# A change to a kernel

A Trainium2 kernel in raw Bass for eight cores. Each change is traced through the code before it is run; then its result is given, and at the end why.

## The inputs

From the reference program:

~~~python
D_MODEL = 1024
BATCH = 1
SEQ = 256
DEPTH = 1
MIX_WIDTH = D_MODEL
FOURIER_WIDTH = D_MODEL // 4
FOURIER_GROUPS = 4
FOURIER_GROUP_DIM = FOURIER_WIDTH // FOURIER_GROUPS
ATTN_WIDTH = MIX_WIDTH - FOURIER_WIDTH
HEAD_DIM = 64
ATTN_HEADS = ATTN_WIDTH // HEAD_DIM
IN_PROJ_WIDTH = FOURIER_WIDTH + 3 * ATTN_WIDTH
DILATED_BRANCHES = ((128, 1), (512, 4), (2048, 16))
Q_BLOCK = 128
ROPE_THETA = 10000.0
NEG_INF = -1e30
PEER_N_KEYS = 128
PEER_N_EXPERTS = PEER_N_KEYS * PEER_N_KEYS
PEER_HEADS = 8
PEER_KEY_DIM = 128
PEER_HALF = PEER_KEY_DIM // 2
PEER_TOPK = 16
TOKEN_CHUNK = 128
LN_EPS = 1e-5
DEEPNORM_ALPHA = (2.0 * DEPTH) ** 0.25
DEEPNORM_BETA = (8.0 * DEPTH) ** -0.25
kernel_name = "hymba_fnet_longnet_peer_encoder"
_drawn_inputs = setup_inputs
def setup_inputs(seed: int = 0) -> dict:
    key = jax.random.key(seed)
    ks = jax.random.split(key, 18)
    d = D_MODEL
    x = _normal(ks[0], (BATCH, SEQ, d), 1.0)
    c = _normal(ks[1], (BATCH, d), 1.0)
    positions = (jnp.arange(SEQ, dtype=jnp.int32)[None, :]
                 + jax.random.randint(ks[2], (BATCH, 1), 0, 1024, dtype=jnp.int32))
    w_ada = _normal(ks[3], (DEPTH, d, 6 * d), 0.2 * d ** -0.5)
    b_ada = _normal(ks[4], (DEPTH, 6 * d), 0.01)
    w_in = _normal(ks[5], (DEPTH, d, IN_PROJ_WIDTH), d ** -0.5)
    b_in = _normal(ks[6], (DEPTH, IN_PROJ_WIDTH), 0.01)
    w_fourier = _normal(ks[7], (DEPTH, FOURIER_GROUPS, FOURIER_GROUP_DIM, FOURIER_GROUP_DIM), FOURIER_GROUP_DIM ** -0.5)
    w_out = _normal(ks[8], (DEPTH, MIX_WIDTH, d), DEEPNORM_BETA * MIX_WIDTH ** -0.5)
    b_out = _normal(ks[9], (DEPTH, d), 0.01)
    ln1_gain = 1.0 + _normal(ks[10], (DEPTH, d), 0.02)
    ln1_bias = _normal(ks[11], (DEPTH, d), 0.02)
    w_peer_q = _normal(ks[12], (DEPTH, d, PEER_HEADS * PEER_KEY_DIM), d ** -0.5)
    peer_subkeys = _normal(ks[13], (DEPTH, PEER_HEADS, 2, PEER_N_KEYS, PEER_HALF), PEER_HALF ** -0.5)
    peer_u = _normal(ks[14], (DEPTH, PEER_N_EXPERTS, d), d ** -0.5)
    peer_v = _normal(ks[15], (DEPTH, PEER_N_EXPERTS, d), DEEPNORM_BETA)
    ln2_gain = 1.0 + _normal(ks[16], (DEPTH, d), 0.02)
    ln2_bias = _normal(ks[17], (DEPTH, d), 0.02)
    return {"x": x, "c": c, "positions": positions,
            "w_ada": w_ada, "b_ada": b_ada, "w_in": w_in, "b_in": b_in,
            "w_fourier": w_fourier, "w_out": w_out, "b_out": b_out,
            "ln1_gain": ln1_gain, "ln1_bias": ln1_bias,
            "w_peer_q": w_peer_q, "peer_subkeys": peer_subkeys,
            "peer_u": peer_u, "peer_v": peer_v,
            "ln2_gain": ln2_gain, "ln2_bias": ln2_bias}
def setup_inputs(seed=0):
    import zlib
    import numpy as np
    out = dict(_drawn_inputs(seed))
    spreads = {}
    factors = {'b_in': 3.024, 'ln2_gain': 2.86, 'ln2_bias': 2.874}
    for name, (base, spread) in spreads.items():
        noise = np.random.default_rng([zlib.crc32(name.encode()), seed]).standard_normal(out[name].shape)
        drawn = base * np.exp(spread * noise) if base else spread * noise
        out[name] = __import__('jax').numpy.asarray(drawn.astype(out[name].dtype))
    for name, factor in factors.items():
        out[name] = (out[name] * factor).astype(out[name].dtype)
    return out
~~~

## The kernel

This version passes the check below. Parts that the changes do not touch are left out, as marked.

~~~python
import math
import numpy as np
import concourse.bass as bass
from concourse import mybir
from contextlib import ExitStack
NCORES = 8
D, S = 1024, 256
KD = D // 128
OWN = S // NCORES
NJ = 128 // OWN
QC = D // NJ
FW, AW, NH, HD = 256, 768, 12, 64
NI = NH // NJ
NEXP, NK, PH, TOPK = 16384, 128, 8, 16
ALPHA = 2.0 ** 0.25
EPS = 1e-5
HEAD = [[2 * j, (8, 10, 9, 11)[j], 2 * j + 1] for j in range(NJ)]
WK, WV, WQ, WF, WEND = 0, AW, 2 * AW, 3 * AW, 3 * AW + FW
PITCH = 4096 + 256
WIN_PITCH, X_PITCH = 2 * WEND + 256, 2 * D + 256
T_MASK, T_SEQ, T_SUM, T_FREQ, T_IOTA, T_END = 0, 64, 192, 256, 288, 304
R_GAIN1, R_BIAS1, R_GAIN2, R_BIAS2, R_END = (n * QC for n in range(5))
R_GATE1, R_BOUT, R_GATE2, R_SPREAD = (n * QC for n in range(4))
R_OPEN_END = R_SPREAD + 128
M_C, M_SCALE1, M_SHIFT1, M_SCALE2, M_SHIFT2, M_VALUE, M_END = 0, 8, 16, 24, 32, 40, 46
K_TABLE, K_WF, K_CHAN, K_SMALL, K_POS, K_END = 0, 304, 432, 560, 608, 616
SLOTS = 9
GATHERS = 2 * TOPK
IDS_AT = (0, 1, 8, 16, 17, 24)
LATE = 2
SPLIT, HALF = 3, QC // 2
KEEP = {**{n: (512, 512) for n in range(GATHERS - 8, GATHERS - 3)}, GATHERS - 3: (512,)}
KEEP_LAST = 256
LOW_DVE = 512
def peer_encoder(nc, x, pack, rows, open_rows, in_bias, ada1, win, wmid, skt,
                 peer_uv, out):
    f32, f32r, i32, u32 = mybir.dt.float32, mybir.dt.float32r, mybir.dt.int32, mybir.dt.uint32
    ALU, ACT, AX = mybir.AluOpType, mybir.ActivationFunctionType, mybir.AxisListType
    with ExitStack() as ctx:
        base = (nc.sbuf_base + 63) // 64 * 64
        top = [0]
        def at(name, word, n, dt=f32):
            return nc.alloc_sbuf_tensor_at(name, [128, n], dt, offset=base + 4 * word)
        def new(name, n, dt=f32):
            top[0] += (n + 7) // 8 * 8
            return at(name, top[0] - (n + 7) // 8 * 8, n, dt)
        def sem(name):
            return ctx.enter_context(nc.semaphore(name))
        SLOT = [9216 * (n // 2) + 4096 * (n % 2) for n in range(8)]
        top[0] = 36864
        piece = [at(f"slot{n}", SLOT[n], 4096 + 1024 * (n % 2)) for n in range(8)]
        experts = at("experts", SLOT[4], SLOTS * 2 * D)
        STAGE = SLOT[7]
        rows4 = at("rows4", STAGE, R_END + NI * HD)
        bias_row = at("bias_row", STAGE + 1216, AW + FW)
        win_hi = [at(f"win_hi{q}", SLOT[2 * q], 2 * 2 * AW, f32r) for q in range(4)]
        win_lo = [at(f"win_lo{q}", SLOT[2 * q + 1], 2 * WEND, f32r) for q in range(4)]
        R1, R2, R3 = top[0], top[0] + 2048, top[0] + 4096
        top[0] += 6144
        hn = at("hn", R1, 2048)
        keys = at("keys", R1, 2 * AW)
        skT = at("skT", R1, PH * NK)
        hnT = at("hnT", R2, KD * S)
        keyT = at("keyT", R2, 6 * S)
        hT_hi = at("hT_hi", R3, KD * S, f32r)
        hT_lo = at("hT_lo", R2, KD * S, f32r)
        vals = at("vals", R3, 2 * AW)
        h2x = at("h2x", R3, KD * 128)
        prob, probT = new("prob", NI * S), new("probT", NI * S)
        wsel = at("wsel", top[0] - 2 * NI * S, GATHERS * OWN)
        mod2 = at("mod2", top[0] - 2 * NI * S, 2 * QC)
        acc, rope_w = at("acc", top[0] - 2 * NI * S, 512), at("rope_w", top[0] - 2 * NI * S + 512, 192)
        rowq, row_open = new("rowq", R_END), new("row_open", R_OPEN_END)
        xqs, x1, gate1, gate2, tq, hq = (new(n, QC) for n in ("xqs", "x1", "gate1", "gate2", "tq", "hq"))
        ht = at("ht", top[0] - 5 * QC, 2 * 2 * S)
        qr = at("qr", top[0] - 5 * QC, 2 * NI * HD)
        gtn, gt = new("gtn", KD * 64), new("gt", KD * 64)
        cands = at("cands", top[0] - 512, 512)
        mixT, h2T, qpT = new("mixT", KD * OWN), new("h2T", KD * OWN), new("qpT", 2 * 128)
        wcs_mask = new("wcs_mask", 512)
        wcs, mask = wcs_mask[:, 0:256], wcs_mask[:, 256:512]
        ident_t, same_t, group_t = new("ident", 128), new("same", 128), new("group", NJ)
        qz = new("qz", NH * OWN)
        packed = new("packed", K_END)
        const, smalls = packed[:, K_TABLE:K_TABLE + T_END], packed[:, K_SMALL:K_SMALL + M_END]
        wf, chans = packed[:, K_WF:K_WF + 128], packed[:, K_CHAN:K_CHAN + 128]
        poss = packed[:, K_POS:K_POS + 3].bitcast(i32)
        ones = new("ones", 128)
        csil, csilr = new("csil", 8), new("csilr", KD * OWN)
        modc, modc2 = new("modc", 16), new("modc2", 16)
        posf = new("posf", 3)
        rope_t = new("rope_t", 96)
        rope_cs = new("rope_cs", 192)
        stat, stat4 = new("stat", 16), new("stat4", 12 * NJ)
        eps = new("eps", 2)
        smax, ssum = new("smax", 6), new("ssum", 6)
        zt = new("zt", 128)
        subx = at("subx", R2, 512)
        candx = at("candx", R2 + 512, 256)
        onehot = at("onehot", R2 + 768, 256)
        cand8 = at("cand8", R2 + 1024, 64)
        sv, tv = new("sv", 64), new("tv", 32)
        si, tpos = new("si", 64, u32), new("tpos", 32, u32)
        sif, places = new("sif", 64), new("places", 16, u32)
        key_id, ids, lead = new("key_id", 16), new("ids", 32, i32), new("lead", 2)
        late_ids = new("late_ids", 3 * LATE, i32)
        gate, gsum, dots, act_w = new("gate", 32), new("gsum", 4), new("dots", 32), new("act_w", 32)
        assert base + 4 * top[0] <= 229376, top[0]
        PS = ctx.enter_context(nc.psum_tensor("PS", [128, 4096], f32))
        SCORE, PROBT = (7, 2, 5), (4, 1, 3)
        FLIP = (2, 5, 6, 7)
        SUB = ((0, 6), (1, 7))
        def bank(n, a=0, b=512):
            return PS[:, 512 * n + a:512 * n + b]
        group4 = group_t[:, :]
        stat_own, stat_quads = (a.rearrange("p (j b) -> p j b", j=NJ) for a in (stat4[:, 0:6 * NJ], bank(5, 0, 6 * NJ)))
        halves_own = stat4[:, :].rearrange("p (j b) -> p j b", j=NJ)
        halves_quads = bank(5, 0, 12 * NJ)
        ident = ident_t[:, :]
        maskT = const[:, T_MASK:T_MASK + 64].rearrange("p (t n) -> p t n", t=2)
        seq = const[:, T_SEQ:T_SEQ + 128].rearrange("p (t n) -> p t n", t=2)
        seq_sum = const[:, T_SUM:T_SUM + 64]
        same_token = same_t[:, :]
        sel4 = row_open[0:4, R_SPREAD:R_OPEN_END]
        own = same_t[:, 0:OWN]
        freq = const[:, T_FREQ:T_FREQ + 32]
        iota16 = const[:, T_IOTA:T_IOTA + 16]
        hn3 = hn[:, :].rearrange("p (t d) -> p t d", t=2)
        hnT3 = hnT[:, :].rearrange("p (k t) -> p k t", k=KD)
        ht4 = ht[:, :].rearrange("p (b k t) -> p b k t", b=2, k=2)
        hT_hi3 = hT_hi[:, :].rearrange("p (k t) -> p k t", k=KD)
        hT_lo3 = hT_lo[:, :].rearrange("p (k t) -> p k t", k=KD)
        hi3 = [w[:, :].rearrange("p (k n) -> p k n", k=2) for w in win_hi]
        lo3 = [w[:, :].rearrange("p (k n) -> p k n", k=2) for w in win_lo]
        gtn3 = gtn[:, :].rearrange("p (k n) -> p k n", k=KD)
        gt3 = gt[:, :].rearrange("p (k n) -> p k n", k=KD)
        csilr3 = csilr[:, :].rearrange("p (k t) -> p k t", k=KD)
        keys3 = keys[:, :].rearrange("p (t n) -> p t n", t=2)
        keyT3 = keyT[:, :].rearrange("p (n t) -> p n t", n=6)
        vals3 = vals[:, :].rearrange("p (t n) -> p t n", t=2)
        prob3 = prob[:, :].rearrange("p (i k) -> p i k", i=NI)
        probT4 = probT[:, :].rearrange("p (i k q) -> p i k q", i=NI, k=2)
        mixT3 = mixT[:, :].rearrange("p (k t) -> p k t", k=KD)
        h2T4 = h2T[:, :].rearrange("p (b j t) -> p b j t", b=2, j=NJ)
        qz3 = qz[:, :].rearrange("p (i n) -> p i n", i=NI)
        wcs4 = wcs.rearrange("p (n c m) -> p n c m", n=2, c=2)
        skT3 = skT[:, :].rearrange("p (h k) -> p h k", h=PH)
        rope_cs4 = rope_cs[:, :].rearrange("p (a t f) -> p a t f", a=2, t=3)
        rope_w4 = rope_w[:, :].rearrange("p (a t f) -> p a t f", a=2, t=3)
        wsel3 = wsel[:, :].rearrange("p (n t) -> p n t", n=GATHERS)
        def row(n):
            return rowq[:, n:n + QC]
        def expert(n):
            return experts[:, 2 * D * (n % SLOTS):2 * D * (n % SLOTS + 1)]
        def expert_u(n):
            return expert(n)[:, 0:D]
        def expert_v(n):
            return expert(n)[:, D:2 * D]
        def expert_in(eng, n):
            eng.wait_ge(in_expert[n % SLOTS], 16 * (n // SLOTS + 1))
        ADA, WIN = [0, 2, 4, 6], [1, 3, 5, 7]
        OUT, GATE1, SCALE2, SHIFT2, GATE2, PEERQ = 8, 10, 12, 14, 16, 18
        ada3 = [piece[n][:, :].rearrange("p (k n) -> p k n", k=KD) for n in ADA]
        win3 = [piece[n][:, :].rearrange("p (k n) -> p k n", k=2) for n in WIN]
        def mid3(n):
            return piece[n % 8][:, 0:4096].rearrange("p (k n) -> p k n", k=4)
        pe_xq, xq_ok = sem("pe_xq"), sem("xq_ok")
        in_x, in_pack, in_rows, in_open = sem("in_x"), sem("in_pack"), sem("in_rows"), sem("in_open")
        ones_pool, ident_ok, same_ok = sem("ones_pool"), sem("ident_ok"), sem("same_ok")
        in_sk, in_bias_row = sem("in_sk"), sem("in_bias_row")
        in_piece = [sem(f"in_piece{n}") for n in range(20)]
        in_half = [sem(f"in_half{n}") for n in range(5)]
        in_expert = [sem(f"in_expert{n}") for n in range(SLOTS)]
        in_late_v = [[sem(f"in_late_v{n}_{h}") for n in range(LATE)] for h in range(2)]
        stored = sem("stored")
        ones_ok, qz_zero, csil_ok, csilr_ok = sem("ones_ok"), sem("qz_zero"), sem("csil_ok"), sem("csilr_ok")
        pe_rows, rows_ok, hn_ok, pe_hnT, hnT_ok = (
            sem("pe_rows"), sem("rows_ok"), sem("hn_ok"), sem("pe_hnT"), sem("hnT_ok"))
        pe_gt, gtn_ok, pe_wcs, wcs_ok = sem("pe_gt"), sem("gtn_ok"), sem("pe_wcs"), sem("wcs_ok")
        whi_ok, wlo_dve, wlo_pool, hth_ok, htl_ok = (
            sem("whi_ok"), sem("wlo_dve"), sem("wlo_pool"), sem("hth_ok"), sem("htl_ok"))
        var_ok, root_ok, ang_ok, sin_ok = sem("var_ok"), sem("root_ok"), sem("ang_ok"), sem("sin_ok")
        acc_ok, pe_mod, mod_ok, hT_dve, hT_act, gt_ok = (
            sem("acc_ok"), sem("pe_mod"), sem("mod_ok"), sem("hT_dve"), sem("hT_act"), sem("gt_ok"))
        pe_q, pe_k, pe_v, pe_win = sem("pe_q"), sem("pe_k"), sem("pe_v"), sem("pe_win")
        rope_q, rope_k, pe_qT, qz_ok, pe_kT, kT_dve, kT_act, v_ok, zt_ok = (
            sem("rope_q"), sem("rope_k"), sem("pe_qT"), sem("qz_ok"), sem("pe_kT"), sem("kT_dve"),
            sem("kT_act"), sem("v_ok"), sem("zt_ok"))
        pe_score, smax_ok, exp_ok, norm_ok, pe_pT, pT_ok = (
            sem("pe_score"), sem("smax_ok"), sem("exp_ok"), sem("norm_ok"), sem("pe_pT"), sem("pT_ok"))
        pe_av, pe_mixa, mixa_ok, mix_ok, pe_z = (
            sem("pe_av"), sem("pe_mixa"), sem("mixa_ok"), sem("mix_ok"), sem("pe_z"))
        pe_gate, pe_mod2, mod2_ok, pe_mod2T, modc2_ok = (
            sem("pe_gate"), sem("pe_mod2"), sem("mod2_ok"), sem("pe_mod2T"), sem("modc2_ok"))
        h2x_ok = sem("h2x_ok")
        ms_ok, pe_stats, hq_ok, pe_hqT, h2T_ok = (
            sem("ms_ok"), sem("pe_stats"), sem("hq_ok"), sem("pe_hqT"), sem("h2T_ok"))
        pe_q2, q2_ok, pe_qpT, qpT_ok, pe_sub, pe_hrep = (
            sem("pe_q2"), sem("q2_ok"), sem("pe_qpT"), sem("qpT_ok"), sem("pe_sub"), sem("pe_hrep"))
        ids_ok, late_ok, topv_ok, gexp_ok, dot_ok, gelu_ok, wsel_ok, pe_y = (
            sem("ids_ok"), sem("late_ok"), sem("topv_ok"), sem("gexp_ok"), sem("dot_ok"), sem("gelu_ok"), sem("wsel_ok"), sem("pe_y"))
        pe_late, final_ok = sem("pe_late"), sem("final_ok")
        dve_chain, topk_chain, pool_chain = sem("dve_chain"), sem("topk_chain"), sem("pool_chain")
        block = ctx.enter_context(nc.Block())
        @block.sync
        def _(sp):
            sp.dma_start(hn[0:32, :], x[0:32, 0:2 * D]).then_inc(in_x, 16)
            sp.dma_start(hn[32:128, :], x[32:128, 0:2 * D]).then_inc(in_x, 16)
            sp.dma_start(packed[:, :], pack).then_inc(in_pack, 16)
            for n in (*range(16), PEERQ, PEERQ + 1, GATE2, GATE2 + 1):
                slot = piece[n % 8]
                if n == 7:
                    sp.wait_ge(pe_wcs, 1)
                if n in (8, 10, 12, 14):
                    sp.wait_ge(pe_win, (n - 8) // 2 + 1)
                if n == PEERQ:
                    sp.wait_ge(pe_gate, 1)
                if n == GATE2:
                    sp.wait_ge(pe_z, 1)
                if n in ADA:
                    sp.dma_start(slot[:, :], ada1[n // 2, :, 0:4096]).then_inc(in_piece[n], 16)
                elif n in WIN:
                    sp.dma_start(slot[:, 0:WEND], win[n // 2, :, 0:WEND]).then_inc(in_half[n // 2], 16)
                    sp.dma_start(slot[:, WEND:], win[n // 2, :, WEND:2 * WEND]).then_inc(in_piece[n], 16)
                elif n == PEERQ + 1:
                    sp.dma_start(slot[:, 0:2048], wmid[n - 8, :, 0:2048]).then_inc(in_half[4], 16)
                    sp.dma_start(slot[:, 2048:4096], wmid[n - 8, :, 2048:4096]).then_inc(in_piece[n], 16)
                else:
                    sp.dma_start(slot[:, 0:4096], wmid[n - 8, :, 0:4096]).then_inc(in_piece[n], 16)
                if n == PEERQ + 1:
                    sp.wait_ge(pe_kT, 4)
                    sp.dma_start(skT[:, :], skt).then_inc(in_sk, 16)
            sp.wait_ge(final_ok, 1)
            sp.dma_start(out, hq[:, :]).then_inc(stored, 16)
            sp.wait_ge(stored, 16)
        @block.gpsimd
        def _(pool):
# ... lines 238 to 243 left out
            def link(ins):
                count[0] += 1
                ins.then_inc(pool_chain, 1)
                pool.wait_ge(pool_chain, count[0])
# ... lines 248 to 253 left out
            TURN = 2.0 * math.pi
# ... lines 255 to 257 left out
            ROUND = 12582912.0
# ... lines 259 to 271 left out
            for q in range(4):
                for kk in range(2):
                    pool.wait_ge(whi_ok, 2 * q + kk + 1)
                    c = slice(LOW_DVE, 2 * AW)
                    pool.tensor_tensor(lo3[q][:, kk, c], win3[q][:, kk, c], hi3[q][:, kk, c].bitcast(f32),
                                       ALU.subtract).then_inc(wlo_pool, 1)
            for n in range(GATHERS - LATE):
                if n in IDS_AT:
                    pool.wait_ge(ids_ok, IDS_AT.index(n) + 1)
                if n >= SLOTS:
                    pool.wait_ge(pe_y, n - SLOTS + 1)
                pool.indirect_dma_start(expert(n), None, peer_uv,
                                        bass.IndirectOffsetOnAxis(ap=ids[:, n:n + 1], axis=0))\
# ... lines 285 to 288 left out
            for i in range(LATE):
                n = GATHERS - LATE + i
                pool.wait_ge(pe_y, n - SLOTS + 1)
                pool.indirect_dma_start(expert_u(n), None, half_rows,
                                        bass.IndirectOffsetOnAxis(ap=late_ids[:, i:i + 1], axis=0))\
                    .then_inc(in_expert[n % SLOTS], 16)
            for h in range(2):
                for i in range(LATE):
                    c = (1 + h) * LATE + i
                    pool.indirect_dma_start(expert_v(GATHERS - LATE + i)[:, D // 2 * h:D // 2 * h + D // 2], None,
                                            quarter_rows,
                                            bass.IndirectOffsetOnAxis(ap=late_ids[:, c:c + 1], axis=0))\
                        .then_inc(in_late_v[h][i], 16)
        @block.scalar
        def _(act):
# ... lines 304 to 308 left out
            act.wait_ge(pe_xq, 1)
            act.activation(xqs[:, :], bank(5, 0, QC), ACT.Copy).then_inc(xq_ok, 1)
            roots = [0]
            def root():
                roots[0] += 1
                act.wait_ge(var_ok, roots[0])
                act.activation(stat[:, 14:15], stat[:, 13:14], ACT.Sqrt, bias=eps[:, 0:1]).then_inc(root_ok, 1)
            root()
            root()
            act.wait_ge(pe_rows, 1)
            act.activation(rowq[:, :], PS[:, 3072:3072 + R_END], ACT.Copy).then_inc(rows_ok, 1)
            for b in range(4):
                act.wait_ge(pe_hnT, b + 1)
                act.activation(hnT3[:, 2 * b:2 * b + 2, :], bank(FLIP[b]).rearrange("p (k t) -> p k t", k=2),
                               ACT.Copy).then_inc(hnT_ok, 1)
            act.wait_ge(pe_wcs, 1)
            act.activation(wcs_mask[:, :], bank(5), ACT.Copy).then_inc(wcs_ok, 1)
            def upper_weights(q, kk):
                act.wait_ge(acc_ok, q + 1)
                act.wait_ge(*((in_half[q], 16) if kk == 0 else (in_piece[WIN[q]], 16)))
                act.activation(hi3[q][:, kk, :], win3[q][:, kk, 0:2 * AW], ACT.Copy).then_inc(whi_ok, 1)
            for q in range(4):
                k = 2 * q + 1
# ... lines 332 to 339 left out
                act.wait_ge(hT_dve, q + 1)
                act.activation(hT_hi3[:, 2 * q:2 * q + 2, :], ht4[:, q % 2, :, :], ACT.Copy).then_inc(hth_ok, 1)
                if q == 0:
                    act.wait_ge(pe_gt, 1)
                    act.activation(gtn[:, :], bank(2), ACT.Copy).then_inc(gtn_ok, 1)
                upper_weights(q, 1)
                if q == 0:
# ... lines 347 to 349 left out
            act.wait_ge(qz_zero, 1)
            act.activation(qz3[0:64, 0, :], bank(7, 0, 128)[0:64, :], ACT.Copy)
            act.activation(qz3[64:128, 1, 64:128], bank(7, 64, 128)[64:128, :], ACT.Copy)
            act.activation(qz3[0:64, 1, 0:64], bank(7, 128, 192)[0:64, :], ACT.Copy)
            act.activation(qz3[64:128, 2, :], bank(7, 128, 256)[64:128, :], ACT.Copy).then_inc(qz_ok, 1)
            act.activation(eps[:, 1:2], eps[:, 0:1], ACT.Exp)
            act.wait_ge(pe_v, 1)
            for t in range(2):
                act.wait_ge(rope_k, t + 1)
                act.activation(vals3[:, t, :], PS[:, 1536 * t + AW:1536 * t + 2 * AW], ACT.Copy).then_inc(v_ok, 1)
            act.wait_ge(pe_win, 4)
            act.activation(zt[:, :], bank(6, 192, 320), ACT.Copy).then_inc(zt_ok, 1)
            act.wait_ge(pe_kT, 3)
            act.activation(keyT3[:, 2:4, :], bank(6).rearrange("p (n t) -> p n t", n=2), ACT.Copy).then_inc(kT_act, 1)
            for i in range(NI):
                act.wait_ge(smax_ok, i + 1)
                act.activation(prob3[:, i, :], prob3[:, i, :], ACT.Exp, bias=smax[:, 3 + i:4 + i],
                               accum_out=ssum[:, i:i + 1]).then_inc(exp_ok, 1)
            act.wait_ge(pe_mixa, 1)
            act.activation(mixT3[:, 0:2, :], bank(6, 0, 64).rearrange("p (k t) -> p k t", k=2), ACT.Copy)\
                .then_inc(mixa_ok, 1)
            for i in range(NI):
                act.wait_ge(pe_pT, i + 1)
                act.activation(probT4[:, i, :, :], bank(PROBT[i], 0, S).rearrange("p (k q) -> p k q", k=2), ACT.Copy)\
                    .then_inc(pT_ok, 1)
            act.activation(eps[:, 1:2], eps[:, 0:1], ACT.Sqrt)
            root()
            root()
            act.wait_ge(pe_mod2, 1)
            act.activation(mod2[:, :], bank(2), ACT.Copy).then_inc(mod2_ok, 1)
            act.wait_ge(h2T_ok, 1)
            act.activation(h2x[:, :].rearrange("p (n j t) -> p n j t", n=KD, j=NJ),
                           h2T[:, :].rearrange("p (n t) -> p n t", n=KD).unsqueeze(2)
                           .to_broadcast([128, KD, NJ, OWN]), ACT.Copy).then_inc(h2x_ok, 1)
            act.wait_ge(pe_q2, 1)
            act.activation(tq[:, :], bank(2, 0, QC), ACT.Copy).then_inc(q2_ok, 1)
            act.wait_ge(pe_qpT, 1)
            act.activation(qpT[:, :], bank(4, 0, 256), ACT.Copy).then_inc(qpT_ok, 1)
            for b in range(2):
                act.wait_ge(topv_ok, b + 1)
                act.activation(gate[:, 16 * b:16 * b + 16], gate[:, 16 * b:16 * b + 16], ACT.Exp,
                               accum_out=gsum[:, b:b + 1]).then_inc(gexp_ok, 1)
            for n in range(GATHERS):
                act.wait_ge(dot_ok, n + 1)
                act.activation(act_w[:, n:n + 1], dots[:, n:n + 1], ACT.Gelu).then_inc(gelu_ok, 1)
            act.activation(eps[:, 1:2], eps[:, 0:1], ACT.Sqrt)
            root()
        @block.vector
        def _(dve):
            count = {}
            def link(ins, signal=None):
                s = dve_chain if signal is None else signal
                count[id(s)] = count.get(id(s), 0) + 1
                ins.then_inc(s, 1)
                dve.wait_ge(s, count[id(s)])
            roots, means = [0], [0]
            def inverse_root():
                roots[0] += 1
                dve.wait_ge(root_ok, roots[0])
                link(dve.reciprocal(stat[:, 15:16], stat[:, 14:15]))
            def normalise_tile(t):
                for n in range(2):
                    link(dve.bn_stats(stat[:, 6 * n:6 * n + 6], hn3[:, t, 512 * n:512 * n + 512]))
                link(dve.bn_aggr(stat[:, 12:14], stat[:, 0:12].rearrange("p (a b) -> p a b", a=2)), var_ok)
                inverse_root()
                if t == 0:
                    dve.wait_ge(pe_xq, 1)
                link(dve.tensor_scalar(hn3[:, t, :], hn3[:, t, :], stat[:, 12:13], stat[:, 15:16],
                                       ALU.subtract, ALU.mult), hn_ok)
            def quad_statistics(src):
                link(dve.bn_stats(stat[:, 0:6], src))
                link(dve.tensor_tensor(stat_own, stat[:, 0:6].unsqueeze(1).to_broadcast([128, NJ, 6]),
                                       group4.unsqueeze(2).to_broadcast([128, NJ, 6]), ALU.mult), ms_ok)
                means[0] += 1
                dve.wait_ge(pe_stats, means[0])
                link(dve.bn_aggr(stat[:, 12:14], stat_quads), var_ok)
            def weigh(q):
                dve.wait_ge(in_piece[ADA[q]], 16)
                if q >= 1:
                    dve.wait_ge(pe_mod, q)
                w = ada3[q]
                link(dve.tensor_scalar(acc[:, :], w[:, 0, :], csil[:, 0:1], None, ALU.mult))
                for k in range(1, KD):
                    link(dve.scalar_tensor_tensor(acc[:, :], w[:, k, :], csil[:, k:k + 1], acc[:, :],
                                                  ALU.mult, ALU.add), acc_ok if k == KD - 1 else None)
            def lower_weights(q, kk):
                dve.wait_ge(whi_ok, 2 * q + kk + 1)
                c = slice(0, LOW_DVE)
                dve.tensor_tensor(lo3[q][:, kk, c], win3[q][:, kk, c], hi3[q][:, kk, c].bitcast(f32),
                                  ALU.subtract).then_inc(wlo_dve, 1)
            def rotate(src, dst, tmp, n, t):
                s3, d3 = (a.rearrange("p (n two f) -> p n two f", two=2, f=32) for a in (src, dst))
                t3 = tmp.rearrange("p (n two f) -> p n two f", two=2, f=32)
                cs, sn = (rope_cs4[:, a, t, :].unsqueeze(1).to_broadcast([128, n, 32]) for a in range(2))
                dve.tensor_tensor(t3[:, :, 0, :], s3[:, :, 1, :], sn, ALU.mult)
                dve.tensor_tensor(t3[:, :, 1, :], s3[:, :, 0, :], sn, ALU.mult)
                dve.tensor_tensor(d3[:, :, 0, :], s3[:, :, 0, :], cs, ALU.mult)
                link(dve.tensor_tensor(d3[:, :, 1, :], s3[:, :, 1, :], cs, ALU.mult))
                link(dve.tensor_tensor(d3[:, :, 0, :], d3[:, :, 0, :], t3[:, :, 0, :], ALU.subtract))
                return dve.tensor_tensor(d3[:, :, 1, :], d3[:, :, 1, :], t3[:, :, 1, :], ALU.add)
# ... lines 450 to 454 left out
            dve.wait_ge(csil_ok, 1)
            dve.tensor_copy(csilr3, csil[:, :].unsqueeze(2).to_broadcast([128, KD, OWN])).then_inc(csilr_ok, 1)
            dve.wait_ge(ident_ok, 1)
            dve.tensor_reduce(group_t[:, :], ident.rearrange("p (j t) -> p j t", j=NJ), AX.X, ALU.add)
            link(dve.tensor_reduce(own, ident.rearrange("p (j t) -> p t j", j=NJ), AX.X, ALU.add))
            link(dve.tensor_copy(same_t[:, OWN:].rearrange("p (j t) -> p j t", j=NJ - 1),
                                 own.unsqueeze(1).to_broadcast([128, NJ - 1, OWN])), same_ok)
            for q in range(4):
                weigh(q)
# ... lines 464 to 491 left out
            for t in range(2):
                link(rotate(PS[:, 1536 * t:1536 * t + AW], keys3[:, t, :], prob[:, :], NH, t), rope_k)
            for n, b, after in ((0, 0, 2), (4, 3, 4)):
                dve.wait_ge(pe_kT, after)
# ... lines 496 to 507 left out
            dve.tensor_tensor(mixT3[:, 2:8, :], bank(0, 0, 192).rearrange("p (k t) -> p k t", k=6),
                              smalls[:, M_VALUE:M_VALUE + 6].unsqueeze(2).to_broadcast([128, 6, OWN]),
                              ALU.add).then_inc(mix_ok, 1)
            dve.wait_ge(rows_ok, 1)
# ... lines 512 to 533 left out
            h2 = h2T[:, :].rearrange("p (n t) -> p n t", n=8)
            link(dve.tensor_tensor(h2, hqT, modc2[:, 0:8].unsqueeze(2).to_broadcast([128, 8, OWN]), ALU.mult))
            link(dve.tensor_tensor(h2, h2, modc2[:, 8:16].unsqueeze(2).to_broadcast([128, 8, OWN]), ALU.add), h2T_ok)
            done = [0]
            def signal(ins):
                done[0] += 1
                ins.then_inc(topk_chain, 1)
                return done[0]
            def each(op, lists, after):
                n = []
                for a, one in enumerate(lists):
                    if after:
                        dve.wait_ge(topk_chain, after[a])
                    n.append(signal(op(*one)))
                return n
            def first8(lists):
                n = each(lambda v, x, best, where: dve.max(best[:, 0:8], v), lists, None)
                n = each(lambda v, x, best, where: dve.max_index(where[:, 0:8], best[:, 0:8], v), lists, n)
                dve.wait_ge(topk_chain, n[-1])
            def next8(lists):
                n = each(lambda v, x, best, where: dve.match_replace(x, best[:, 0:8], v, -3.0e38), lists, None)
                n = each(lambda v, x, best, where: dve.max(best[:, 8:16], x), lists, n)
                n = each(lambda v, x, best, where: dve.max_index(where[:, 8:16], best[:, 8:16], x), lists, n)
                dve.wait_ge(topk_chain, n[-1])
            def sums(b, cand, width):
                n0 = 32 * b
                c3 = cand.rearrange("p (a b) -> p a b", a=width)
                link(dve.tensor_tensor(c3, sv[:, n0:n0 + width].unsqueeze(2).to_broadcast([128, width, width]),
                                       sv[:, n0 + 16:n0 + 16 + width].unsqueeze(1).to_broadcast([128, width, width]),
                                       ALU.add))
# ... lines 564 to 609 left out
            def dot(n):
                expert_in(dve, n)
                u = expert_u(n)
                dve.tensor_tensor_reduce(out=u, in0=u, in1=PS[:, 2048:3072], scale=1.0, scalar=0.0, op0=ALU.mult,
                                         op1=ALU.add, accum_out=dots[:, n:n + 1]).then_inc(dot_ok, 1)
            def select(n):
                dve.wait_ge(gelu_ok, n + 1)
                dve.tensor_scalar(wsel3[:, n, :], own, act_w[:, n:n + 1], gate[:, n:n + 1], ALU.mult, ALU.mult)\
                    .then_inc(wsel_ok, 1)
            for n in range(GATHERS - LATE):
                if n == 4:
# ... lines 621 to 624 left out
                select(n)
            dve.wait_ge(pe_y, GATHERS - SPLIT)
            link(dve.tensor_tensor(hq[:, :], bank(2, 0, QC), gate2[:, :], ALU.mult))
            link(dve.tensor_tensor(x1[:, :], x1[:, :], hq[:, :], ALU.add))
# ... lines 629 to 633 left out
            for h in range(2):
                c = slice(HALF * h, HALF * h + HALF)
                dve.wait_ge(pe_late, h + 1)
                link(dve.tensor_tensor(hq[:, c], bank(h, 0, HALF), gate2[:, c], ALU.mult))
                link(dve.tensor_tensor(x1[:, c], x1[:, c], hq[:, c], ALU.add))
# ... lines 639 to 645 left out
            dve.scalar_tensor_tensor(hq[:, :], x1[:, :], stat[:, 15:16], row(R_BIAS2), ALU.mult, ALU.add)\
                .then_inc(final_ok, 1)
        @block.tensor
        def _(pe):
            mm = pe.matmul
            def flip(dst, src):
                return pe.transpose(dst, src, ident)
            def quad(n, a=0, j=0):
                return PS[32 * j:32 * j + 32, 512 * n + a:512 * n + a + QC]
            pe.wait_ge(ones_ok, 1)
# ... lines 656 to 691 left out
            for h0 in (0, 64):
                for n in range(2):
                    for c in range(2):
                        mm(PS[h0:h0 + 64, 2560 + 128 * n + 64 * c:2624 + 128 * n + 64 * c],
                           chans[h0:h0 + 64, 64 * c:64 * c + 64], wf[h0:h0 + 64, 64 * n:64 * n + 64],
                           start=True, stop=True)
            for j in range(NJ):
                for t in range(2):
                    last = mm(PS[32 * j:32 * j + 32, 2816 + 128 * t:2944 + 128 * t], maskT[:, t, :], ident,
                              start=True, stop=True)
            last.then_inc(pe_wcs, 1)
            def mod_columns(q):
                pe.wait_ge(acc_ok, q + 1)
                for a in range(4):
                    last = mm(bank(7, 4 * q + a, 4 * q + a + 1), acc[:, 128 * a:128 * a + 128], ones[:, 0:1],
                              start=True, stop=True)
                last.then_inc(pe_mod, 1)
            mod_columns(0)
            for k in range(KD):
                for t in range(2):
                    last = mm(bank(2, 64 * k, 64 * k + 64), hn3[:, t, 128 * k:128 * k + 128], seq[:, t, :],
                              start=t == 0, stop=t == 1)
            last.then_inc(pe_gt, 1)
            for q in range(4):
                w, end = win3[q], q == 3
                def tokens(kk, ns):
                    for t in range(2):
                        for n in ns:
                            tok, c = slice(128 * t, 128 * t + 128), slice(512 * n, 512 * n + 512)
                            k = 2 * q + kk
                            products = ((hT_hi3, hi3[q]), (hT_hi3, lo3[q]), (hT_lo3, hi3[q]))
                            for i, (h, weights) in enumerate(products):
                                last = mm(bank(3 * t + n), h[:, k, tok], weights[:, kk, c],
                                          start=n == 2 and k == 0 and i == 0, stop=k == KD - 1 and i == 2,
                                          skip_group_check=True)
                    return last
                for kk in range(2):
# ... lines 729 to 731 left out
                    for j in range(NJ):
                        c0 = WQ + NI * HD * j
                        last = mm(PS[32 * j:32 * j + 32, 3072:3072 + NI * HD], ht4[:, q % 2, kk, 0:OWN],
                                  w[:, kk, c0:c0 + NI * HD], start=False, stop=end and kk == 1,
                                  skip_group_check=True)
                    if end and kk == 1:
# ... lines 738 to 760 left out
                for n in range(2):
                    for kk in range(2):
                        last = mm(bank(6, 192 + 64 * n, 256 + 64 * n), w[:, kk, WF + 128 * n:WF + 128 * n + 128],
                                  gt3[:, 2 * q + kk, :], start=False, stop=end and kk == 1, skip_group_check=True)
                last.then_inc(pe_win, 1)
            def quad_product(first, left, n, a, done=None, opening=None, chunks=range(KD), opened=False):
                if opening is not None:
                    mm(bank(n, a, a + QC), sel4, row_open[0:4, opening:opening + QC], start=True, stop=False,
                       skip_group_check=True)
                for k in chunks:
                    if k % 4 == 0:
                        pe.wait_ge(in_piece[first + k // 4], 16)
                    for j in range(NJ):
                        last = mm(quad(n, a, j), left(k), mid3(first + k // 4)[:, k % 4, QC * j:QC * j + QC],
                                  start=k == 0 and opening is None and not opened, stop=k == KD - 1,
                                  skip_group_check=True)
                if done is not None:
                    last.then_inc(done, 1)
            def by_cond(k):
                return csilr3[:, k, :]
            def key_pairs(pairs, b, tiles):
                for n in pairs:
                    for t in tiles:
                        last = flip(bank(b, (n % 2) * S + 128 * t, (n % 2) * S + 128 * t + 128),
                                    keys3[:, t, 128 * n:128 * n + 128])
                last.then_inc(pe_kT, 1)
# ... lines 787 to 801 left out
            for i in range(NI):
                for j in range(NJ):
                    c0 = 512 * SCORE[i]
                    last = mm(PS[32 * j:32 * j + 32, c0:c0 + S], qz3[:, i, 32 * j:32 * j + 32],
                              keyT3[:, HEAD[j][i] // 2, :], start=True, stop=True)
                last.then_inc(pe_score, 1)
            for n in range(2):
                for c in range(2):
                    for h0 in (0, 64):
                        last = mm(PS[h0:h0 + 64, 3072 + 32 * n:3104 + 32 * n], wcs4[h0:h0 + 64, n, c, :],
                                  zt[h0:h0 + 64, 64 * n + 32 * c:64 * n + 32 * c + 32], start=c == 0, stop=c == 1)
            last.then_inc(pe_mixa, 1)
            quad_product(GATE1, by_cond, 1, QC, pe_gate, chunks=range(4, KD))
            for i in range(NI):
# ... lines 816 to 818 left out
                last.then_inc(pe_pT, 1)
            mm(bank(5, QC, 2 * QC), sel4, row_open[0:4, R_BOUT:R_BOUT + QC], start=True, stop=False,
               skip_group_check=True)
            for i in range(NI):
                pe.wait_ge(pT_ok, i + 1)
                for j in range(NJ):
                    h = HEAD[j][i]
                    p0, c0 = 64 * (h % 2), 32 * (h // 2)
                    for k in range(2):
                        last = mm(PS[p0:p0 + 64, c0:c0 + 32], vals3[:, k, HD * h:HD * h + HD],
                                  probT4[:, i, k, 32 * j:32 * j + 32], start=k == 0, stop=k == 1)
            last.then_inc(pe_av, 1)
# ... lines 831 to 833 left out
            def stats_of_quads(n):
                pe.wait_ge(ms_ok, n)
                pe.wait_ge(same_ok, 1)
                mm(stat_quads, same_token, stat_own, start=True, stop=True).then_inc(pe_stats, 1)
            quad_product(SCALE2, by_cond, 2, 0, chunks=range(3))
            stats_of_quads(1)
# ... lines 840 to 851 left out
            for k in range(KD):
# ... lines 853 to 856 left out
                for j in range(NJ):
                    last = mm(quad(2, 0, j), h2T4[:, k % 2, k // 2, :],
                              mid3(PEERQ + k // 4)[:, k % 4, QC * j:QC * j + QC], start=k == 0, stop=k == KD - 1)
            last.then_inc(pe_q2, 1)
            pe.wait_ge(q2_ok, 1)
            for b in range(2):
                last = flip(bank(4, 128 * b, 128 * b + 128), tq[:, 128 * b:128 * b + 128])
            last.then_inc(pe_qpT, 1)
            pe.wait_ge(qpT_ok, 1)
            pe.wait_ge(in_sk, 16)
            for b in range(2):
                for s in range(2):
                    for j in range(NJ):
                        c0 = 512 * SUB[b][s]
                        last = mm(PS[32 * j:32 * j + 32, c0:c0 + NK],
                                  qpT[64 * s:64 * s + 64, 128 * b + 32 * j:128 * b + 32 * j + 32],
                                  skT3[64 * s:64 * s + 64, 2 * j + b, :], start=True, stop=True)
                last.then_inc(pe_sub, 1)
            pe.wait_ge(h2x_ok, 1)
            for k in range(KD):
                n = 4 * (k % 2) + k // 2
                last = flip(PS[:, 2048 + 128 * k:2048 + 128 * k + 128], h2x[:, 128 * n:128 * n + 128])
            last.then_inc(pe_hrep, 1)
            quad_product(GATE2, by_cond, 3, 0, pe_gate, R_GATE2)
            def keep_at_work(widths):
                for width in widths:
                    mm(bank(7, 0, width), ident, packed[:, 0:width], start=True, stop=True)
            for n in range(GATHERS - SPLIT):
                pe.wait_ge(wsel_ok, n + 1)
                expert_in(pe, n)
                v = expert_v(n).rearrange("p (h j c) -> p h j c", h=2, j=NJ)
                for j in range(NJ):
                    last = mm(quad(2, 0, j).rearrange("p (h c) -> p h c", h=2), wsel3[:, n, :], v[:, :, j, :],
                              start=n == 0, stop=n == GATHERS - SPLIT - 1)
                last.then_inc(pe_y, 1)
                keep_at_work(KEEP.get(n, ()))
            def half_product(n, h):
                for j in range(NJ):
                    c0 = D // 2 * h + HALF * j
                    last = mm(PS[32 * j:32 * j + 32, 512 * h:512 * h + HALF], wsel3[:, n, :], expert_v(n)[:, c0:c0 + HALF],
                              start=n == GATHERS - SPLIT, stop=n == GATHERS - 1)
                return last
            n = GATHERS - SPLIT
            pe.wait_ge(wsel_ok, n + 1)
            expert_in(pe, n)
            half_product(n, 0)
            half_product(n, 1).then_inc(pe_y, 1)
            keep_at_work(KEEP[n])
            for h in range(2):
                for i in range(LATE):
                    n = GATHERS - LATE + i
                    pe.wait_ge(wsel_ok, n + 1)
                    pe.wait_ge(in_late_v[h][i], 16)
                    last = half_product(n, h)
                last.then_inc(pe_late, 1)
            keep_at_work((KEEP_LAST,))
            pe.wait_ge(ms_ok, 3)
            mm(halves_quads, same_token, stat4[:, :], start=True, stop=True).then_inc(pe_stats, 1)
def constant_table(core):
    tab = np.zeros((128, T_END), np.float64)
    token = (OWN * core + np.arange(S)) % S
    own = OWN * core + np.arange(OWN)
    off = token[None, :] - own[:, None]
    n = np.zeros(off.shape)
    for window, dil in ((128, 1), (512, 4), (2048, 16)):
        n += (off % dil == 0) & (np.abs(off) <= window // 2)
    mask = np.where(n > 0, np.log(np.maximum(n, 1)), -1e30) * HD ** 0.5
    tab[:, T_MASK:T_MASK + 64] = mask.reshape(OWN, 2, 128).transpose(2, 1, 0).reshape(128, 64)
    ang = 2 * np.pi * ((token[:, None] * (OWN * core + np.arange(OWN))[None, :]) % S) / S
    both = np.concatenate([np.cos(ang), -np.sin(ang)], 1) / math.sqrt(S * HD)
    tab[:, T_SEQ:T_SEQ + 128] = both.reshape(2, 128, 64).transpose(1, 0, 2).reshape(128, 128)
# ... lines 928 to 931 left out
def channel_table():
    c = np.arange(64)
    ang = 2 * np.pi * (np.outer(c, c) % 64) / 64
    return np.tile(np.concatenate([np.cos(ang), np.sin(ang)], 1), (2, 1)).astype(np.float32)
def kernel(x, c, positions, w_ada, b_ada, w_in, b_in, w_fourier, w_out, b_out, ln1_gain, ln1_bias, w_peer_q,
# ... lines 937 to 944 left out
    def columns(v):
        return v.reshape(KD, 128).T
    def pairs(v):
        return v.reshape(NJ, 2, 128).transpose(2, 1, 0).reshape(128, KD)
# ... lines 949 to 953 left out
    rows = np.ascontiguousarray(np.concatenate(
        [v.reshape(NJ, QC) for v in (ln1_gain[0], ln1_bias[0], ln2_gain[0], ln2_bias[0])] +
        [bin_[q_order].reshape(NJ, NI * HD)], 1))
    spread = np.float32(np.arange(NJ)[:, None] == np.arange(128)[None, :] // OWN)
    open_rows = np.ascontiguousarray(np.concatenate(
        [v.reshape(NJ, QC) for v in (bada[2 * D:3 * D], b_out[0], bada[5 * D:6 * D])] + [spread], 1))
# ... lines 960 to 975 left out
    for core in range(NCORES):
        token = (OWN * core + np.arange(S)) % S
        own = slice(OWN * core, OWN * core + OWN)
        xr = np.ascontiguousarray(x[0][token].reshape(2, 128, D).transpose(1, 0, 2)).reshape(128, 2 * D)
        xr = np.concatenate([xr, np.zeros((128, X_PITCH - 2 * D), np.float32)], 1)
        pos = np.ascontiguousarray(np.concatenate(
            [positions[0][token].reshape(2, 128).T, np.tile(positions[0, own], NJ)[:, None]], 1))
# ... lines 983 to 988 left out
        in_maps.append({"x": xr, "pack": pack, **shared})
    nc = bacc.Bacc("TRN2", target_bir_lowering=False, num_devices=NCORES)
    names = ["x", "pack", "rows", "open_rows", "in_bias", "ada1", "win", "wmid", "skt", "peer_uv"]
    args = [nc.dram_tensor(n, in_maps[0][n].shape, mybir.dt.from_np(in_maps[0][n].dtype), kind="ExternalInput").ap()
            for n in names]
    out = nc.dram_tensor("out", (128, QC), mybir.dt.float32, kind="ExternalOutput").ap()
    peer_encoder(nc, *args, out)
    r = run_bass_kernel_spmd(nc, in_maps, core_ids=list(range(NCORES)))
    parts = [r.results[n]["out"].reshape(NJ, OWN, QC).transpose(1, 0, 2).reshape(OWN, D) for n in range(NCORES)]
    return np.concatenate(parts, 0)[None]
~~~

## The check

Each version is built for the chip and then run in the instruction-level simulator with its race detector on. The run must end, and the outputs must be finite and agree with the reference within bounds. A version can fail by a data race, a semaphore race, a deadlock, NaN or inf, wrong values, a read of memory that it has not written, or a refusal by the build. The simulator fills memory that was never written with NaN and refuses most reads of bytes that still belong to an earlier tile. The race detector takes semaphore waits and drains, with what follows from them, as order. Queue order serves between TensorE's matmuls and transposes, except in the row-tile case below; on another engine it does not order a compute instruction's write after an earlier compute instruction's read, whatever the distance. It also counts as data races, when nothing orders them, two engines on one PSUM bank and 32-partition quadrant, reads included; two matmuls from different row tiles of one tiling mode into one bank and quadrant; and two Pool instructions in which different Q7 cores both read or both write the same 16 partitions, the cores being counted from each operand's start partition. A wait on an engine's compute instruction covers its earlier compute instructions. Most reads of SBUF or PSUM bytes last written under another tensor's name are refused, padding included.

## Change 1, to the kernel above

~~~diff
--- before.py
+++ after.py
@@ -29,7 +29,8 @@
 IDS_AT = (0, 1, 8, 16, 17, 24)
 LATE = 2
 SPLIT, HALF = 3, QC // 2
-KEEP = {**{n: (512, 512) for n in range(GATHERS - 8, GATHERS - 3)}, GATHERS - 3: (512,)}
+WIDE = GATHERS - 6
+KEEP = {**{n: (512, 512) for n in range(WIDE, GATHERS - 3)}, GATHERS - 3: (512,)}
 KEEP_LAST = 256
 LOW_DVE = 512
 def peer_encoder(nc, x, pack, rows, open_rows, in_bias, ada1, win, wmid, skt,
@@ -99,6 +100,7 @@
         candx = at("candx", R2 + 512, 256)
         onehot = at("onehot", R2 + 768, 256)
         cand8 = at("cand8", R2 + 1024, 64)
+        wide_sum = at("wide_sum", R2, D)
         sv, tv = new("sv", 64), new("tv", 32)
         si, tpos = new("si", 64, u32), new("tpos", 32, u32)
         sif, places = new("sif", 64), new("places", 16, u32)
@@ -148,6 +150,8 @@
         rope_cs4 = rope_cs[:, :].rearrange("p (a t f) -> p a t f", a=2, t=3)
         rope_w4 = rope_w[:, :].rearrange("p (a t f) -> p a t f", a=2, t=3)
         wsel3 = wsel[:, :].rearrange("p (n t) -> p n t", n=GATHERS)
+        wide_banks = PS[0:OWN, 0:1024]
+        wide4 = wide_sum[0:OWN, :].rearrange("p (h j c) -> p h j c", h=2, j=NJ)
         def row(n):
             return rowq[:, n:n + QC]
         def expert(n):
@@ -199,7 +203,7 @@
             sem("pe_q2"), sem("q2_ok"), sem("pe_qpT"), sem("qpT_ok"), sem("pe_sub"), sem("pe_hrep"))
         ids_ok, late_ok, topv_ok, gexp_ok, dot_ok, gelu_ok, wsel_ok, pe_y = (
             sem("ids_ok"), sem("late_ok"), sem("topv_ok"), sem("gexp_ok"), sem("dot_ok"), sem("gelu_ok"), sem("wsel_ok"), sem("pe_y"))
-        pe_late, final_ok = sem("pe_late"), sem("final_ok")
+        pe_late, wide_ok, final_ok = sem("pe_late"), sem("wide_ok"), sem("final_ok")
         dve_chain, topk_chain, pool_chain = sem("dve_chain"), sem("topk_chain"), sem("pool_chain")
         block = ctx.enter_context(nc.Block())
         @block.sync
@@ -392,6 +396,9 @@
             for n in range(GATHERS):
                 act.wait_ge(dot_ok, n + 1)
                 act.activation(act_w[:, n:n + 1], dots[:, n:n + 1], ACT.Gelu).then_inc(gelu_ok, 1)
+                if n == WIDE:
+                    act.wait_ge(pe_y, WIDE)
+                    act.activation(wide_sum[0:OWN, :], wide_banks, ACT.Copy).then_inc(wide_ok, 1)
             act.activation(eps[:, 1:2], eps[:, 0:1], ACT.Sqrt)
             root()
         @block.vector
@@ -881,13 +888,25 @@
             def keep_at_work(widths):
                 for width in widths:
                     mm(bank(7, 0, width), ident, packed[:, 0:width], start=True, stop=True)
-            for n in range(GATHERS - SPLIT):
+            for n in range(WIDE):
+                pe.wait_ge(wsel_ok, n + 1)
+                expert_in(pe, n)
+                for h in range(2):
+                    last = mm(wide_banks[:, 512 * h:512 * h + 512], wsel3[:, n, :],
+                              expert_v(n)[:, 512 * h:512 * h + 512], start=n == 0, stop=n == WIDE - 1)
+                last.then_inc(pe_y, 1)
+            for n in range(WIDE, GATHERS - SPLIT):
                 pe.wait_ge(wsel_ok, n + 1)
                 expert_in(pe, n)
                 v = expert_v(n).rearrange("p (h j c) -> p h j c", h=2, j=NJ)
                 for j in range(NJ):
                     last = mm(quad(2, 0, j).rearrange("p (h c) -> p h c", h=2), wsel3[:, n, :], v[:, :, j, :],
-                              start=n == 0, stop=n == GATHERS - SPLIT - 1)
+                              start=n == WIDE, stop=n == GATHERS - SPLIT - 1)
+                if n == WIDE + 1:
+                    pe.wait_ge(wide_ok, 1)
+                    for j in range(NJ):
+                        mm(quad(2, 0, j).rearrange("p (h c) -> p h c", h=2), ident[0:OWN, 0:OWN], wide4[:, :, j, :],
+                           start=False, stop=False)
                 last.then_inc(pe_y, 1)
                 keep_at_work(KEEP.get(n, ()))
             def half_product(n, h):
~~~

### Trace

**Step 1, the hunks in order.**
- Constants: `WIDE = GATHERS - 6` = 26. `KEEP` now has keys 26, 27, 28 with (512, 512) and 29 with (512,). Keys 24 and 25 go.
- `wide_sum` at R2, 1024 f32 words, laid over `subx`, `candx`, `onehot` and older R2 tensors.
- Views: `wide_banks = PS[0:32, 0:1024]` is banks 0 and 1, quadrant 0. `wide4` is [32, 2, 4, 128].
- One new semaphore, `wide_ok`.
- Scalar queue: after gelu 26, a wait for `pe_y` 26, then a copy of `wide_banks` into `wide_sum[0:32]`.
- TensorE: rows 0..25 use two 512-column products each into banks 0 and 1. Rows 26..28 keep the four quad products into bank 2. At n = 27 four identity products add `wide4`.

**Step 2, constants.** `KEEP.get(n, ())` is now called only for n = 26..28, and `KEEP[n]` later has n = 29, which exists. `keep_at_work` still writes bank 7 from `ident` and `packed`. The dropped keys remove filler matmuls with no increment, so no wait goes with them.

**Step 3, space and the new operand's bytes.** `at` does not move `top`, so the footprint is the same. `wide_sum` spans R2 .. R2+1024 words and `cand8` starts at R2+1024, so they touch without overlap. The expert area runs from word 18432 for 9·2048 = 18432 words and ends at 36864 = R1, clear of R2. TensorE reads `wide4`, all of rows 0..31 and columns 0..1023, and the ACT copy writes exactly those under that name. No padding is read.

**Step 4, are old R2 users finished when ACT writes?** ACT's write comes after `act.wait_ge(dot_ok, 27)` and `act.wait_ge(pe_y, 26)`. The first covers every Vector instruction before dot 26, and the second every TensorE one up to n = 25, including reads of `keyT` and `hT_lo`. The top-k scratch must precede dot 26. ACT waits for `topv_ok` 2 before its gelu loop, so both batches' candidate values precede gelu 0. Ids for rows 24 on require the sixth `ids_ok`, and that gather must land before dot 24. The late ids' arithmetic is in left-out lines; nothing printed places an R2 read after dot 26.

**Step 5, banks 0 and 1 at n = 0.** Could a Vector instruction still be reading subkey scores there? `SUB = ((0, 6), (1, 7))` puts scores in banks 0 and 1. TensorE writes wide n = 0 after `pe.wait_ge(wsel_ok, 1)`. select(0) waits for `gelu_ok` 1, which on ACT follows `topv_ok` 2. The top values come from `sums`, which uses `sv`. `first8` and `next8` both end in `dve.wait_ge(topk_chain, n[-1])`, so the PSUM reads by `max`, `max_index` and `match_replace` finish earlier. The wait chain closes this for bank 1 as well as bank 0.

**Step 6, matmul shapes and accumulation by hand.** n = 0: lhsT `wsel3[:, 0, :]` is [128, 32], rhs [128, 512], output [32, 512] f32. That is one full bank, starting at partition 0. start is true for h = 0 (bank 0) and h = 1 (bank 1). These are separate zero regions, so neither clears the other. n = 13 accumulates. n = 25 stops and its h = 1 product increments `pe_y` to 26. The PSUM page has a matmul without `first_mm` add where the bit is set; n = 0 set all 512 columns of quadrant 0 in each bank.

**Step 7, ACT's copy.** Input PS[0:32, 0:1024] crosses two banks; the Trainium skill's advanced details allow one instruction to read several PSUM banks on trn2. Output is SBUF f32, same shape. Who touches banks 0 or 1 meanwhile? TensorE after n = 25 goes to bank 2 (n = 26, 27) and bank 7 (fillers), and the dots read banks 4 and 5. The next writer of banks 0 and 1 is `half_product` at n = 29, after `pe.wait_ge(wide_ok, 1)` at n = 27. No conflict window remains. The copy's source is complete because TensorE products finish in program order.

**Step 8, does anything wait in a circle?** ACT at n = 26 wants `pe_y` 26, so TensorE's n = 25, so `wsel_ok` 26, so gelu 25, already issued. Its gather 25 waits for `pe_y` 17. TensorE at n = 27 wants `wsel_ok` 28, so gelu 27, which follows the copy on ACT; the copy depends only on n ≤ 25. Then `wide_ok` is already due. Gathers 26..28 need `pe_y` 18..20, and late gather 30 needs 22. All are met; there is no cycle.

**Step 9, counts.** `pe_y` rises once per n: 26 after the wide loop, 29 after n = 28, 30 after n = 29. The Vector wait for `GATHERS - SPLIT` = 29 still means that bank 2 is complete, the identity products preceding the n = 27 increment. Pool slot reuse waits for n - 8, still the product of row n - 9. `wide_ok` has one increment and one wait, and all `pe_y` increments come from TensorE, so no foreign increment meets a wait.

**Step 10, the merge into bank 2.** n = 26 opens each quadrant with start, n = 27 adds, and then `mm(quad(2,0,j), ident[0:32,0:32], wide4[:, :, j, :], start=False)` adds. K = 32, M = 32, 256 columns; both operands start at partition 0 and the output at 32j, so the tile is (0, 32j). Columns: `wide_sum` holds v's natural order h·512 + j·128 + c, the same split as `v` in the quad loop. Rows: token t of `wsel3` lands at partition t and the identity carries it to 32j + t. Value and place agree.

Is this a row-tile clash in bank 2? The four merges all use row tile 0 in the 32-row mode, into different quadrants. The others span all 128 rows, a different tiling mode. The check counts row tiles of one mode, so queue order serves. Stop comes at n = 28.

**Step 11, the later group.** `half_product` at n = 29 has start true on columns 0..255 of banks 0 and 1 in all quadrants. Its `first_mm` clears bits of quadrant 0 after the wide total has been copied out. Columns 256..511 keep old data, but Vector reads only `bank(h, 0, HALF)`.

**Step 12, weighing.** No printed line yields a fault. The riskiest new access is the reuse of banks 0 and 1, closed on entry by `topv_ok` through `wsel_ok` and on exit by `wide_ok`. Next is `wide_sum` over the top-k scratch, closed by `dot_ok` 27 so far as printed lines show. The remaining doubt is unseen scratch use. The forecast is that the version passes.

Verdict before the run: it passes the check (chance of passing: 87 in 100).

### Result

The version passed the check. It also gave the right result on a Trainium2 chip.

## Why change 1 passed

A near version failed with a data race:

~~~text
PsumBankConflict: PSUM bank conflict (core 0): PE WRITE(PS) and the earlier Activation READ(PS) both use PSUM bank 7, partitions 0-31, and nothing orders them: the earlier instruction is Activation instruction #84 and engine PE is only synchronized with Activation instructions through #83.
Prior Instruction I-575 : ACT Activation wait:S[pe_y]>=26 out=[dt.float32@wide_sum_123_set:[[1024, 32], [1, 1024]]] in=[dt.float32@PS_set+3072:[[4096, 32], [1, 1024]], 0, 1, 0] func=ActivationFunctionType.Copy  update:S[wide_ok]++1
[cut]
~~~

From that version to this one:

~~~diff
--- before.py
+++ after.py
@@ -151,5 +151,5 @@
         rope_w4 = rope_w[:, :].rearrange("p (a t f) -> p a t f", a=2, t=3)
         wsel3 = wsel[:, :].rearrange("p (n t) -> p n t", n=GATHERS)
-        wide_banks = PS[0:OWN, 3072:4096]
+        wide_banks = PS[0:OWN, 0:1024]
         wide4 = wide_sum[0:OWN, :].rearrange("p (h j c) -> p h j c", h=2, j=NJ)
         def row(n):
~~~

The fragile place is ACT's copy of `wide_banks`. It is issued after gelu 26, and TensorE is ordered behind it only at n = 27: by `pe.wait_ge(wsel_ok, n + 1)`, which there reaches gelu 27 behind the copy on ACT, and then by `pe.wait_ge(wide_ok, 1)`. Before those waits TensorE runs the four n = 26 products into bank 2 and then `keep_at_work(KEEP.get(n, ()))`. `KEEP[26]` is (512, 512), and each filler writes `bank(7, 0, width)` through the full `ident`, so it touches partitions 0-31.

`wide_banks = PS[0:OWN, 0:1024]` keeps the copy in banks 0 and 1. No TensorE instruction writes there between n = 25 and `half_product` at n = 29, which follows the wait.

The near version's `PS[0:OWN, 3072:4096]` is banks 6 and 7. Its message pairs a PE write with Activation #84, the copy, on bank 7, and says PE is synchronized only through #83. The PE instruction is not named. The code leaves only an n = 26 filler: `pe.wait_ge(wsel_ok, n + 1)` at n = 26 reaches back to gelu 26, the activation just before the copy, the same wait at n = 27 reaches past the copy, and between the two only the fillers write bank 7.

The deciding rule comes from the check and the PSUM skill page: two engines on one bank and quadrant must be ordered, whichever columns they use.

The trace in hindsight. The forecast was right. Step 7 decided it: it put the fillers in bank 7 and found no writer of banks 0 and 1 before `wide_ok`.

Step 8 is false in "the copy depends only on n ≤ 25". ACT issues the copy after `act.wait_ge(dot_ok, n + 1)` with n = 26, so it also needs dot 26. That dot's gather needs `pe_y` 18, so there is still no cycle.

Step 9 is false in "the identity products preceding the n = 27 increment". `last` is still the fourth n = 27 quad product, which is issued before them, so `last.then_inc(pe_y, 1)` fires on that product. Bank 2 is nevertheless complete at 29, because the n = 28 products come after the identity products in TensorE's order.

Step 11 is false in "columns 0..255" and "Columns 256..511 keep old data". `HALF` is 128, so columns 0..127 are written and 128..511 keep old data.

Step 4 rested partly on left-out scratch lines. The pass settles in the simulator that no unordered or foreign-name access of `wide_sum` is met. The right chip result is a separate run.

To carry over. When a PSUM result is left for another engine to copy while TensorE goes on, list every matmul issued before TensorE's wait for that copy, fillers included, and check that none writes the copied bank and quadrant.
